# A change to a kernel

A Trainium2 kernel in raw Bass for eight cores. Each change is traced through the code before it is run; then its result is given, and at the end why.

## The inputs

From the reference program:

~~~python
D_MODEL = 1024
BATCH = 8
SEQ = 4096
DEPTH = 1
DA_HEADS = 4
DA_HEAD_DIM = 64
DA_V_DIM = 2 * DA_HEAD_DIM
DA_WIDTH = DA_HEADS * DA_V_DIM
QK_WIDTH = DA_HEADS * 2 * DA_HEAD_DIM
FT_GROUPS = 4
FT_GROUP_DIM = 128
FT_WIDTH = FT_GROUPS * FT_GROUP_DIM
MIX_WIDTH = DA_WIDTH + FT_WIDTH
IN_PROJ_WIDTH = 2 * QK_WIDTH + DA_WIDTH + FT_WIDTH
D_FF = 2816
CONV_WIDTH = 3
Q_BLOCK = 128
EPS = 1e-6
SUBLN_EPS = 1e-5
def setup_inputs(seed: int = 0) -> dict:
    key = jax.random.key(seed)
    ks = jax.random.split(key, 16)
    f32 = jnp.float32
    nrm = lambda k, shape, s: (jax.random.normal(k, shape, f32) * s)
    return {
        "x": jax.random.normal(ks[0], (BATCH, SEQ, D_MODEL), f32),
        "g_mix": 1.0 + nrm(ks[1], (DEPTH, D_MODEL), 0.02),
        "w_in": nrm(ks[2], (DEPTH, D_MODEL, IN_PROJ_WIDTH), D_MODEL ** -0.5),
        "lambda_q1": nrm(ks[3], (DEPTH, DA_HEAD_DIM), 0.1),
        "lambda_k1": nrm(ks[4], (DEPTH, DA_HEAD_DIM), 0.1),
        "lambda_q2": nrm(ks[5], (DEPTH, DA_HEAD_DIM), 0.1),
        "lambda_k2": nrm(ks[6], (DEPTH, DA_HEAD_DIM), 0.1),
        "g_subln": 1.0 + nrm(ks[7], (DEPTH, DA_V_DIM), 0.02),
        "w_ft": nrm(ks[8], (DEPTH, FT_GROUPS, FT_GROUP_DIM, FT_GROUP_DIM), FT_GROUP_DIM ** -0.5),
        "w_out": nrm(ks[9], (DEPTH, MIX_WIDTH, D_MODEL), MIX_WIDTH ** -0.5),
        "g_ffn": 1.0 + nrm(ks[10], (DEPTH, D_MODEL), 0.02),
        "w_up": nrm(ks[11], (DEPTH, D_MODEL, 2 * D_FF), D_MODEL ** -0.5),
        "w_conv": nrm(ks[12], (DEPTH, CONV_WIDTH, 2 * D_FF), CONV_WIDTH ** -0.5),
        "b_conv": nrm(ks[13], (DEPTH, 2 * D_FF), 0.01),
        "w_down": nrm(ks[14], (DEPTH, D_FF, D_MODEL), D_FF ** -0.5),
        "g_final": 1.0 + nrm(ks[15], (D_MODEL,), 0.02),
    }
~~~

## The kernel

This version passes the check below. Parts that the changes do not touch are left out, as marked.

~~~python
import math
from contextlib import ExitStack
import numpy as np
import concourse.bass as bass
import concourse.mybir as mybir
from concourse.bass_utils import run_bass_kernel_spmd
F32 = mybir.dt.float32
BF16 = mybir.dt.bfloat16
F16 = mybir.dt.float16
I32 = mybir.dt.int32
AF = mybir.ActivationFunctionType
ALU = mybir.AluOpType
AX = mybir.AxisListType
S_LEN = 4096
D = 1024
NT = S_LEN // 128
KC = D // 128
NH = 4
DFF = 2816
NCH = DFF // 128
EPS = 1e-6
SUBLN_EPS = 1e-5
LAMBDA_INIT = 0.8 - 0.6 * math.exp(0.0)
SLOPES = [2.0 ** (-8.0 * (h + 1) / NH) for h in range(NH)]
PI_IN = 3.1415925
FT_NORM = 1.0 / math.sqrt(4096.0 * 128.0)
def build_program():
    nc = bass.Bass("TRN2", target_bir_lowering=False, dynamic_dma_scratch_size=8192)
    def dr(n, shp, dt=F32, kind="ExternalInput"):
        return nc.dram_tensor(n, shp, dt, kind=kind).ap()
# ... lines 31 to 44 left out
    wup_s = nc.dram_tensor("wup_s", [NCH, 128, 2 * KC * 128], BF16).ap()
    y_s = nc.dram_tensor("y_s", [64, 128, 512], BF16).ap()
    with ExitStack() as st:
        def sb(name, shape, dt, stack=st):
            return stack.enter_context(nc.sbuf_tensor(name, shape, dt))
        def sem(name):
            return st.enter_context(nc.semaphore(name))
        mixT = sb("mixT", [128, 8, S_LEN], BF16)
        ident = sb("ident", [128, 128], BF16)
        gsub = sb("gsub", [128, 128], F32)
        wcv = sb("wcv", [128, 4, 2 * NCH], F32)
        lams = sb("lams", [128, 8], F32)
        nbias = sb("nbias", [128, 1], F32)
        pt = st.enter_context(nc.psum_tensor("pt", [128, 1024], BF16))
        pa = st.enter_context(nc.psum_tensor("pa", [128, 1024], F32))
        pb = st.enter_context(nc.psum_tensor("pb", [128, 1024], F32))
        pc = st.enter_context(nc.psum_tensor("pc", [128, 1536], F32))
        win_sb = mixT[:, 0:4, :].rearrange("p a (b n) -> p (a b) n", n=2048)
        s_iota0, s_const, s_lam, s_lame = sem("w_iota"), sem("w_const"), sem("w_lam"), sem("w_lame")
        s_wupc, s_wcv = sem("w_upcast"), sem("w_conv")
        N_CONST = 5 * 16
        with ExitStack() as phab:
            QT = sb("QT", [128, NH, S_LEN], BF16, phab)
            KT = sb("KT", [128, NH, S_LEN], BF16, phab)
            VA = sb("VA", [128, NT, NH, 129], BF16, phab)
            with ExitStack() as ph:
                NX = 3
                xt = [sb("xt%d" % i, [128, D], F32, ph) for i in range(NX)]
                xn = [sb("xn%d" % i, [128, D], BF16, ph) for i in range(2)]
                junk = sb("junkA", [128, D], BF16, ph)
                ssq = sb("ssqA", [128, 4], F32, ph)
                gmix = sb("gmix", [128, D], F32, ph)
                iota_i = sb("iota_i", [128, 128], I32, ph)
                lamt = sb("lamt", [128, 4, 64], F32, ph)
                hT = [sb("hT%d" % i, [128, KC, 512], BF16, ph) for i in range(2)]
                s_x = [sem("a_x%d" % i) for i in range(NX)]
                s_win = [sem("a_win%d" % i) for i in range(4)]
# ... lines 82 to 86 left out
                NSP = NT // 4
                def on_scalar(oi):
                    return oi < 8 and oi % 2 == 0
                def evicted(n):
                    sp, oi = divmod(n, 12)
                    if on_scalar(oi):
                        return s_evA, 4 * sp + oi // 2 + 1
                    return s_evD, 8 * sp + (oi // 2 + 1 if oi < 8 else oi - 8 + 5)
                def a_sync(e):
                    def load_x(t):
                        if t >= NX:
                            e.wait_ge(s_xn, t - NX + 1)
                        e.dma_start(out=xt[t % NX][:], in_=x_d[t * 128:(t + 1) * 128, :]).then_inc(s_x[t % NX], 16)
# ... lines 100 to 102 left out
                    load_x(2)
                    e.dma_start(out=gsub[:], in_=gsub_d.partition_broadcast(128)).then_inc(s_const, 16)
                    for i, ld in enumerate((lq1_d, lk1_d, lq2_d, lk2_d)):
                        e.dma_start(out=lamt[:, i, :], in_=ld.partition_broadcast(128)).then_inc(s_const, 16)
                    for t in range(3, NT):
                        load_x(t)
                def a_pool(e):
                    e.iota(iota_i[:], pattern=[[1, 128]], base=0, channel_multiplier=-1).then_inc(s_iota0, 1)
                    wsrc = win_d.rearrange("(k p) n -> p k n", p=128)
                    for q, c0 in ((2, 1024), (0, 0), (1, 512), (3, 1536)):
                        e.dma_start(out=win_sb[:, :, c0:c0 + 512], in_=wsrc[:, :, c0:c0 + 512]).then_inc(s_win[q], 16)
                    e.memset(VA[:, :, :, 128:129], 1.0)
                    usrc = wup_d.rearrange("(k p) (a i c) -> k a p i c", p=128, a=2, c=128)
                    udst = wup_s.rearrange("i p (a k c) -> k a p i c", a=2, k=KC)
                    e.wait_ge(s_xn, 4)
                    for kc in range(KC):
                        for a in range(2):
                            e.dma_start(out=udst[kc, a], in_=usrc[kc, a]).then_inc(s_wupc, 16)
                def a_tensor(e):
                    e.wait_ge(s_ident, 1)
                    for sp in range(NSP + 1):
                        for tt in range(4):
                            t = sp * 4 + tt
                            if sp < NSP:
# ... lines 127 to 129 left out
                                for kc in range(KC):
                                    ins = e.transpose(pt[:, kc * 128:(kc + 1) * 128], xn[t % 2][:, kc * 128:(kc + 1) * 128], ident[:])
                                ins.then_inc(s_tr, 1)
                            if sp > 0:
                                hs = (sp - 1) % 2
                                for oi in range(tt * 3, tt * 3 + 3):
# ... lines 136 to 138 left out
                                    if oi == 0:
                                        e.wait_ge(s_hT, 4 * sp)
                                    if sp == 1 and oi % 4 == 0:
                                        e.wait_ge(s_win[(0, 1, 3)[oi // 4]], 16)
                                    if n >= 3:
                                        e.wait_ge(*evicted(n - 3))
                                    for kc in range(KC):
                                        ins = e.matmul(pc[:, bank * 512:(bank + 1) * 512], lhsT=win_sb[:, kc, col0:col0 + 128], rhs=hT[hs][:, kc, :], start=(kc == 0), stop=(kc == KC - 1))
                                    ins.then_inc(s_proj, 1)
                            if sp < NSP:
                                pv = pa if t % 2 == 0 else pb
# ... lines 150 to 154 left out
                                for kc in range(KC):
                                    ins = e.matmul(pv[:, 0:512], lhsT=hT[sp % 2][:, kc, tt * 128:(tt + 1) * 128], rhs=win_sb[:, kc, 1024:1536], start=(kc == 0), stop=(kc == KC - 1))
                                ins.then_inc(s_v, 1)
                def a_scalar(e):
                    def statistics(t):
                        c = t % 4
                        e.wait_ge(s_x[t % NX], 16 * (t // NX + 1))
                        if t >= 4:
                            e.wait_ge(s_xn, t - 3)
                        e.activation(out=junk[:], in_=xt[t % NX][:], func=AF.Square, accum_out=ssq[:, c:c + 1]).then_inc(s_sq, 1)
                        e.wait_ge(s_var, t + 1)
                        e.activation(out=ssq[:, c:c + 1], in_=ssq[:, c:c + 1], func=AF.Ln).then_inc(s_ln, 1)
                        e.wait_ge(s_ln, t + 1)
                        e.activation(out=ssq[:, c:c + 1], in_=ssq[:, c:c + 1], func=AF.Exp, scale=-0.5).then_inc(s_rstd, 1)
                    statistics(0)
                    for sp in range(NSP + 1):
                        for tt in range(4):
                            t = sp * 4 + tt
                            if t + 1 < NT:
                                statistics(t + 1)
                            if sp < NSP:
                                e.wait_ge(s_tr, t + 1)
                                if tt == 0 and sp >= 2:
                                    e.wait_ge(s_proj, 12 * (sp - 1))
                                e.activation(out=hT[sp % 2][:, :, tt * 128:(tt + 1) * 128], in_=pt[:].rearrange("p (k n) -> p k n", k=KC), func=AF.Copy).then_inc(s_hT, 1)
                            if sp > 0:
                                for oi in range(tt * 3, tt * 3 + 3):
                                    n = (sp - 1) * 12 + oi
                                    if on_scalar(oi):
                                        e.wait_ge(s_proj, n + 1)
                                        dst = (QT, KT)[oi // 4]
                                        e.activation(out=dst[:, oi % 4, (sp - 1) * 512:sp * 512], in_=pc[:, n % 3 * 512:(n % 3 + 1) * 512], func=AF.Copy).then_inc(s_evA, 1)
                    e.wait_ge(s_lam, 4)
                    e.activation(out=lams[:, 2:4], in_=lams[:, 0:2], func=AF.Exp).then_inc(s_lame, 1)
                def a_vector(e):
                    def scaled(t):
                        c = t % 4
                        e.wait_ge(s_sq, t + 1)
                        e.tensor_scalar(out=ssq[:, c:c + 1], in0=ssq[:, c:c + 1], scalar1=1.0 / D, scalar2=EPS, op0=ALU.mult, op1=ALU.add).then_inc(s_var, 1)
                        e.wait_ge(s_rstd, t + 1)
                        if t >= 2:
                            e.wait_ge(s_tr, t - 1)
                        e.scalar_tensor_tensor(out=xn[t % 2][:], in0=xt[t % NX][:], scalar=ssq[:, c:c + 1], in1=gmix[:], op0=ALU.mult, op1=ALU.mult).then_inc(s_xn, 1)
                    e.memset(nbias[:], -PI_IN)
                    e.wait_ge(s_iota0, 1)
                    e.tensor_single_scalar(out=ident[:], in_=iota_i[:], scalar=0, op=ALU.is_equal).then_inc(s_ident, 1)
                    e.wait_ge(s_gm, 16)
                    scaled(0)
                    for sp in range(NSP + 1):
                        for tt in range(4):
                            t = sp * 4 + tt
                            if t + 1 < NT:
                                scaled(t + 1)
                            if sp > 0:
                                for oi in range(tt * 3, tt * 3 + 3):
                                    n = (sp - 1) * 12 + oi
                                    if not on_scalar(oi):
                                        e.wait_ge(s_proj, n + 1)
                                        src = pc[:, n % 3 * 512:(n % 3 + 1) * 512]
                                        cols = slice((sp - 1) * 512, sp * 512)
                                        dst = QT[:, oi % 4, cols] if oi < 4 else KT[:, oi % 4, cols] if oi < 8 else mixT[:, 4 + oi % 4, cols]
                                        e.tensor_copy(out=dst, in_=src).then_inc(s_evD, 1)
                            if sp < NSP:
                                e.wait_ge(s_v, t + 1)
                                pv = pa if t % 2 == 0 else pb
                                e.tensor_copy(out=VA[:, t, :, 0:128], in_=pv[:, 0:512].rearrange("p (h v) -> p h v", h=NH)).then_inc(s_vev, 1)
                    e.wait_ge(s_const, N_CONST)
                    e.tensor_scalar(out=gsub[:], in0=gsub[:], scalar1=1.0 - LAMBDA_INIT, scalar2=None, op0=ALU.mult)
                    e.tensor_tensor(out=lamt[:, 0, :], in0=lamt[:, 0, :], in1=lamt[:, 1, :], op=ALU.mult).then_inc(s_lam, 1)
                    e.tensor_tensor(out=lamt[:, 2, :], in0=lamt[:, 2, :], in1=lamt[:, 3, :], op=ALU.mult).then_inc(s_lam, 1)
                    e.wait_ge(s_lam, 1)
                    e.reduce_sum(out=lams[:, 0:1], in_=lamt[:, 0, :], axis=AX.X).then_inc(s_lam, 1)
                    e.wait_ge(s_lam, 2)
                    e.reduce_sum(out=lams[:, 1:2], in_=lamt[:, 2, :], axis=AX.X).then_inc(s_lam, 1)
                    e.wait_ge(s_lame, 1)
                    e.scalar_tensor_tensor(out=lams[:, 4:5], in0=lams[:, 3:4], scalar=-LAMBDA_INIT, in1=lams[:, 2:3], op0=ALU.add, op1=ALU.subtract)
                with nc.Block(no_gpsimd_drain=True) as block:
                    block.sync(a_sync)
                    block.gpsimd(a_pool)
                    block.tensor(a_tensor)
                    block.scalar(a_scalar)
                    block.vector(a_vector)
            with ExitStack() as ph:
                Rcol = sb("Rcol", [128, 60], I32, ph)
                colb = sb("colb", [128, NH, 60], F32, ph)
                R2 = sb("R2", [128, 4], I32, ph)
                R2f = sb("R2f", [128, 4], F32, ph)
                fpm = sb("fpm", [128, NH, 2, 4], F32, ph)
                Qr = sb("Qr", [128, 512], F32, ph)
                Qi = sb("Qi", [128, 512], I32, ph)
                Ti = sb("Ti", [128, 512], I32, ph)
                Tf = sb("Tf", [128, 512], F32, ph)
                Bt = sb("Bt", [128, 4, 512], F16, ph)
                ident16 = sb("ident16", [128, 128], F16, ph)
                Eb = sb("Eb", [128, 3, 2, 512], BF16, ph)
                Oul = sb("Oul", [128, 2, 3, 387], F32, ph)
                num = sb("num", [128, 8, 129], F32, ph)
                rden = sb("rden", [128, 8], F32, ph)
                Pn = sb("Pn", [128, 8, 128], F32, ph)
                o_t = sb("o_t", [128, 4, 128], F32, ph)
                junkB = sb("junkB", [128, 4, 128], F32, ph)
                ssb = sb("ssb", [128, 4], F32, ph)
                on_t = sb("on_t", [128, 4, 128], BF16, ph)
                s_iota, s_tabD, s_fpm = sem("b_iota"), sem("b_tabD"), sem("b_fpm")
                s_Ti, s_Tf, s_Bt = sem("b_Ti"), sem("b_Tf"), sem("b_Bt")
                s_qk, s_exp, s_av, s_avb = sem("b_qk"), sem("b_exp"), sem("b_av"), sem("b_avb")
                s_oev, s_num, s_nrm = sem("b_oev"), sem("b_num"), sem("b_nrm")
                s_ot, s_ss, s_var, s_ln, s_rstd = sem("b_ot"), sem("b_ss"), sem("b_var"), sem("b_ln"), sem("b_rstd")
# ... lines 263 to 268 left out
                inr_steps_of = {h: [si for si, (_, h_, r, kt) in enumerate(steps) if h_ == h and 0 <= kt - 4 * r <= 3] for h in range(NH)}
                def group_of(n, r, kt):
                    return groups_before[n] + (1 if r > 0 and kt >= 4 * r else 0)
                def closes(r, kt):
                    return kt == 4 * r - 1 or kt == NT - 1
                def acc_ap(idx):
                    o0 = (idx // 3) * 512 + (idx % 3) * 129
                    return pc[:, o0:o0 + 129]
                def oul(t, idx):
                    return Oul[:, t, idx // 3, (idx % 3) * 129:(idx % 3) * 129 + 129]
                def b_sync(e):
                    e.dma_start(out=wcv[:, 0:3, :], in_=wconv_d.rearrange("t (c p) -> p t c", p=128), allow_slow_non_contiguous=True).then_inc(s_wcv, 16)
                    e.dma_start(out=wcv[:, 3, :], in_=bconv_d.rearrange("(c p) -> p c", p=128), allow_slow_non_contiguous=True).then_inc(s_wcv, 16)
                def b_pool(e):
                    e.iota(Rcol[:], pattern=[[128, 60]], base=-28 * 128 - 256, channel_multiplier=1)
                    e.iota(R2[:], pattern=[[128, 4]], base=-256, channel_multiplier=1)
                    e.iota(Qi[:], pattern=[[1, 512]], base=-256, channel_multiplier=0).then_inc(s_iota, 1)
                    for h in range(NH):
                        for a in range(4):
                            if h * 4 + a >= 1:
                                e.wait_ge(s_Tf, 4 * (h * 4 + a - 1) + 1)
                            e.iota(Ti[:], pattern=[[-1, 512]], base=128 * a, channel_multiplier=1).then_inc(s_Ti, 1)
                def b_tensor(e):
                    def qk(si):
                        n, h, r, kt = steps[si]
                        a = kt - 4 * r
                        inr = 0 <= a <= 3
                        ps = pa if si % 2 == 0 else pb
                        if si >= 2:
                            e.wait_ge(s_exp, si - 1)
                        for c in range(2):
                            ins = e.matmul(ps[:, c * 512:(c + 1) * 512], lhsT=KT[c * 64:(c + 1) * 64, h, kt * 128:(kt + 1) * 128], rhs=QT[c * 64:(c + 1) * 64, h, r * 512:(r + 1) * 512], start=True, stop=not inr)
                        if inr:
                            e.wait_ge(s_Bt, 4 * (h + 1))
                            for c in range(2):
                                ins = e.matmul(ps[:, c * 512:(c + 1) * 512], lhsT=ident16[:], rhs=Bt[:, a, :], start=False, stop=True)
                        ins.then_inc(s_qk, 1)
                    def av(si):
                        n, h, r, kt = steps[si]
                        g = group_of(n, r, kt)
                        opens = kt == 0 or kt == 4 * r
                        e.wait_ge(s_exp, si + 1)
                        for c in range(2):
                            for j in range(4):
                                idx = c * 4 + j
                                if opens and idx % 3 == 0 and g >= 1:
                                    e.wait_ge(s_oev, 3 * (g - 1) + idx // 3 + 1)
                                ins = e.matmul(acc_ap(idx), lhsT=Eb[:, si % 3, c, j * 128:(j + 1) * 128], rhs=VA[:, kt, h, :], start=(opens and idx % 3 == 0), stop=(closes(r, kt) and idx in (2, 5, 7)))
                                if closes(r, kt) and idx in (2, 5):
                                    ins.then_inc(s_avb, 1)
                        ins.then_inc(s_av, 1)
                    def turn(m):
                        e.wait_ge(s_on, 4 * (m + 1))
                        if m >= 1:
                            e.wait_ge(s_mix, m)
                        for j in range(4):
                            ins = e.transpose(pt[:, j * 128:(j + 1) * 128], on_t[:, j, :], ident[:])
                        ins.then_inc(s_tr, 1)
                    qk(0)
                    qk(1)
                    for si, (n, h, r, kt) in enumerate(steps):
                        if si + 2 < len(steps):
                            qk(si + 2)
                        av(si)
                        if kt == 26 and n >= 1:
                            turn(n - 1)
                    turn(len(blocks) - 1)
                def b_scalar(e):
                    e.wait_ge(s_tabD, 3)
                    for h in range(NH):
                        for q in range(2):
                            ins = e.activation(out=fpm[:, h, q, :], in_=R2f[:], func=AF.Exp, scale=SLOPES[h] * (1 if q == 0 else -1))
                    ins.then_inc(s_fpm, 1)
                    e.wait_ge(s_tabD, 3 + 3 * NH)
                    def rstd(m):
                        e.wait_ge(s_var, m + 1)
                        e.activation(out=ssb[:], in_=ssb[:], func=AF.Ln).then_inc(s_ln, 1)
                        e.wait_ge(s_ln, m + 1)
                        e.activation(out=ssb[:], in_=ssb[:], func=AF.Exp, scale=-0.5).then_inc(s_rstd, 1)
                    for si, (n, h, r, kt) in enumerate(steps):
                        a = kt - 4 * r
                        ps = pa if si % 2 == 0 else pb
                        e.wait_ge(s_qk, si + 1)
                        if si >= 3:
                            e.wait_ge(s_av, si - 2)
                        e.activation(out=Eb[:, si % 3, :, :].rearrange("p c n -> p (c n)"), in_=ps[:, 0:1024], func=AF.Exp, bias=colb[:, h, a + 28:a + 29], scale=0.125).then_inc(s_exp, 1)
                        if kt == 22 and n >= 1:
                            rstd(n - 1)
                    rstd(len(blocks) - 1)
                def b_vector(e):
                    e.wait_ge(s_iota, 1)
                    e.tensor_copy(out=Qr[:], in_=Qi[:]).then_inc(s_tabD, 1)
                    e.tensor_copy(out=R2f[:], in_=R2[:]).then_inc(s_tabD, 1)
                    e.tensor_copy(out=ident16[:], in_=ident[:]).then_inc(s_tabD, 1)
                    for h in range(NH):
                        e.tensor_scalar(out=colb[:, h, 0:28], in0=Rcol[:, 0:28], scalar1=SLOPES[h], scalar2=None, op0=ALU.mult).then_inc(s_tabD, 1)
                        e.tensor_scalar(out=colb[:, h, 32:60], in0=Rcol[:, 32:60], scalar1=-SLOPES[h], scalar2=None, op0=ALU.mult).then_inc(s_tabD, 1)
                        e.memset(colb[:, h, 28:32], 0.0).then_inc(s_tabD, 1)
                    e.wait_ge(s_tabD, 1)
                    def bias_tables(h):
                        for a in range(4):
                            k = h * 4 + a
                            e.wait_ge(s_Ti, k + 1)
                            if k >= 1:
                                e.wait_ge(s_Bt, k)
                            e.tensor_copy(out=Tf[:], in_=Ti[:]).then_inc(s_Tf, 1)
                            e.wait_ge(s_Tf, 4 * k + 1)
                            e.scalar_tensor_tensor(out=Tf[:], in0=Tf[:], scalar=-1.0, in1=Tf[:], op0=ALU.mult, op1=ALU.max).then_inc(s_Tf, 1)
                            e.wait_ge(s_Tf, 4 * k + 2)
                            e.tensor_tensor(out=Tf[:], in0=Tf[:], in1=Qr[:], op=ALU.add).then_inc(s_Tf, 1)
                            e.wait_ge(s_Tf, 4 * k + 3)
                            e.tensor_scalar(out=Tf[:], in0=Tf[:], scalar1=-8.0 * SLOPES[h], scalar2=None, op0=ALU.mult).then_inc(s_Tf, 1)
                            e.wait_ge(s_Tf, 4 * k + 4)
                            if h >= 1:
                                e.wait_ge(s_qk, inr_steps_of[h - 1][-1] + 1)
                            e.tensor_copy(out=Bt[:, a, :], in_=Tf[:]).then_inc(s_Bt, 1)
                    num_before = [0]
                    for _, r in blocks:
                        num_before.append(num_before[-1] + (16 if r > 0 else 8))
                    def combine(m):
                        h, r = blocks[m]
                        for idx in range(8):
                            e.tensor_scalar(out=num[:, idx, :], in0=oul(0, idx), scalar1=fpm[:, h, 0, idx % 4:idx % 4 + 1], scalar2=None, op0=ALU.mult).then_inc(s_num, 1)
                        if r > 0:
                            for idx in range(8):
                                e.wait_ge(s_num, num_before[m] + idx + 1)
                                e.scalar_tensor_tensor(out=num[:, idx, :], in0=oul(1, idx), scalar=fpm[:, h, 1, idx % 4:idx % 4 + 1], in1=num[:, idx, :], op0=ALU.mult, op1=ALU.add).then_inc(s_num, 1)
                        e.wait_ge(s_num, num_before[m + 1])
                        e.reciprocal(out=rden[:], in_=num[:, :, 128]).then_inc(s_nrm, 1)
                        e.wait_ge(s_nrm, 9 * m + 1)
                        for idx in range(8):
                            e.tensor_scalar(out=Pn[:, idx, :], in0=num[:, idx, 0:128], scalar1=rden[:, idx:idx + 1], scalar2=None, op0=ALU.mult).then_inc(s_nrm, 1)
                        e.wait_ge(s_nrm, 9 * (m + 1))
                        e.scalar_tensor_tensor(out=o_t[:], in0=Pn[:, 4:8, :], scalar=lams[:, 4:5], in1=Pn[:, 0:4, :], op0=ALU.mult, op1=ALU.add).then_inc(s_ot, 1)
                        e.wait_ge(s_ot, m + 1)
                        for j in range(4):
                            e.scalar_tensor_tensor(out=junkB[:, j, :], in0=o_t[:, j, :], scalar=1.0, in1=o_t[:, j, :], op0=ALU.mult, op1=ALU.mult, accum_out=ssb[:, j:j + 1]).then_inc(s_ss, 1)
                        e.wait_ge(s_ss, 4 * (m + 1))
                        e.tensor_scalar(out=ssb[:], in0=ssb[:], scalar1=1.0 / 128, scalar2=SUBLN_EPS, op0=ALU.mult, op1=ALU.add).then_inc(s_var, 1)
                    def normalize(m):
                        h, r = blocks[m]
                        e.wait_ge(s_rstd, m + 1)
                        if m >= 1:
                            e.wait_ge(s_tr, m)
                        for j in range(4):
                            e.scalar_tensor_tensor(out=on_t[:, j, :], in0=o_t[:, j, :], scalar=ssb[:, j:j + 1], in1=gsub[:], op0=ALU.mult, op1=ALU.mult).then_inc(s_on, 1)
                        e.wait_ge(s_tr, m + 1)
                        e.tensor_copy(out=mixT[:, h, r * 512:(r + 1) * 512], in_=pt[:, 0:512]).then_inc(s_mix, 1)
                    bias_tables(0)
                    e.wait_ge(s_fpm, 1)
                    for si, (n, h, r, kt) in enumerate(steps):
                        if si + 2 < len(steps) and h + 1 < NH and si + 2 == inr_steps_of[h][-1]:
                            bias_tables(h + 1)
                        if closes(r, kt):
                            g = group_of(n, r, kt)
                            t = 0 if kt == NT - 1 else 1
                            if g >= 1 and kt != NT - 1 and n >= 1:
                                e.wait_ge(s_num, num_before[n])
                            for bk in range(3):
                                w_ = 387 if bk < 2 else 258
                                if bk < 2:
                                    e.wait_ge(s_avb, 2 * g + bk + 1)
                                else:
                                    e.wait_ge(s_av, si + 1)
                                e.tensor_copy(out=Oul[:, t, bk, 0:w_], in_=pc[:, bk * 512:bk * 512 + w_]).then_inc(s_oev, 1)
                            if kt == NT - 1:
                                e.wait_ge(s_oev, 3 * (g + 1))
                        if n >= 1 and kt == 1:
                            combine(n - 1)
                        elif n >= 1 and kt == 26:
                            normalize(n - 1)
                    combine(len(blocks) - 1)
                    normalize(len(blocks) - 1)
                with nc.Block(no_gpsimd_drain=True) as block:
                    block.sync(b_sync)
                    block.gpsimd(b_pool)
                    block.tensor(b_tensor)
                    block.scalar(b_scalar)
                    block.vector(b_vector)
# ... lines 448 to 452 left out
        with ExitStack() as ph:
            NB1 = 64
            YC = 8
            wfs = sb("wfs", [128, 4, 128], F32, ph)
            WC = sb("WC", [128, 256], F32, ph)
            G = sb("G", [128, 4, 256], BF16, ph)
# ... lines 459 to 473 left out
            PH = [sb("PH%d" % i, [128, 16, 128], I32, ph) for i in range(2)]
            MB = sb("MB", [128, NB1, 128], BF16, ph)
# ... lines 476 to 487 left out
            NQ = 64 // YC
# ... lines 489 to 503 left out
            def d_pool(e):
                e.iota(ci[:], pattern=[[1, 128]], base=0, channel_multiplier=0)
                e.iota(part_i[:], pattern=[[0, 1]], base=0, channel_multiplier=1)
                e.iota(row_i[:], pattern=[[1, NB1]], base=0, channel_multiplier=64)
                e.iota(kp_i[:], pattern=[[0, 2], [1, 64]], base=0, channel_multiplier=0)
                e.iota(t2_i[:], pattern=[[1, 64]], base=0, channel_multiplier=0).then_inc(s_iota, 1)
                for c in range(4):
                    e.dma_start(out=Wout[:, 2 * c:2 * c + 2, :], in_=wout_d[c * 256:(c + 1) * 256, :].rearrange("(k p) n -> p k n", p=128)).then_inc(s_wo, 16)
# ... lines 512 to 520 left out
                def step_z(b):
                    ps = pa[:, (b % 2) * 512:(b % 2 + 1) * 512]
                    if b >= 2:
                        e.wait_ge(s_zev, b - 1)
                    for g in range(4):
                        for ri in range(2):
                            ins = e.matmul(ps[ri * 64:(ri + 1) * 64, g * 128:(g + 1) * 128], lhsT=mixT[:, 4 + g, b:S_LEN:64], rhs=G[:, g, ri * 128:(ri + 1) * 128], start=(g == 0), stop=(g == 3))
                    ins.then_inc(s_z, 1)
                def step_y(b):
                    ps = pb[:, (b % 2) * 512:(b % 2 + 1) * 512]
                    if b % 16 == 0:
                        e.wait_ge(s_MB, b // 16 + 1)
                    e.wait_ge(s_zev, b + 1)
                    if b >= 2:
                        e.wait_ge(s_yev, b - 1)
                    e.matmul(ps, lhsT=MB[:, b, :], rhs=Zb[b % 4][:], start=True, stop=True).then_inc(s_y, 1)
# ... lines 537 to 552 left out
            def out_cols(m):
                q, g = divmod(m, 4)
                return mixT[:, 4 + g, :].rearrange("p (kb kq) -> p kb kq", kq=64)[:, :, q * YC:(q + 1) * YC]
            def out_sums(m):
                return pc[:, (m % 3) * 512:(m % 3 + 1) * 512].rearrange("p (k n) -> p n k", k=YC)
# ... lines 558 to 625 left out
        with ExitStack() as ph:
            NX1 = 7
            NB = 8
            HU = 2 * NCH
# ... lines 630 to 644 left out
            HEAD = 5
            up_buf = (pc, pa, pb)
            def fronts_of(b):
                return list(range(4 * b + HEAD, min(4 * b + HEAD + 4, NT)))
            def banks(q):
                return up_buf[q % 3][:, 0:1024].rearrange("p (h n) -> p h n", h=2)
            def f_sync(e):
                def load_wup(n):
                    if n >= 3:
                        e.wait_ge(s_up, 2 * (n - 2))
                    e.dma_start(out=wup[n % 3][:].rearrange("p a k c -> p (a k c)"), in_=wup_s[n % NCH, :, :]).then_inc(s_wup[n % 3], 16)
                def load_x(T):
                    if T >= NX1:
                        e.wait_ge(s_y[T % NX1], 16 * (T // NX1))
                    e.dma_start(out=x1[:, T % NX1, :], in_=x_d[T * 128:(T + 1) * 128, :]).then_inc(s_x[T % NX1], 16)
                def store_y(g):
                    e.wait_ge(s_yn, g + 1)
                    e.dma_start(out=y_d[g * 128:(g + 1) * 128, :], in_=x1[:, g % NX1, :]).then_inc(s_y[g % NX1], 16)
# ... lines 663 to 700 left out
                def turn(T):
                    e.wait_ge(s_xn, T + 1)
                    if T >= 1:
                        e.wait_ge(s_h2T, T)
                    for kc in range(KC):
                        ins = e.transpose(pt[:, kc * 128:(kc + 1) * 128], xn2[T % 2][:, kc * 128:(kc + 1) * 128], ident[:])
                    ins.then_inc(s_tr, 1)
# ... lines 708 to 775 left out
                def transposed(T):
                    e.wait_ge(s_tr, T + 1)
                    e.activation(out=mixT[:, :, T * 128:(T + 1) * 128], in_=pt[:].rearrange("p (k m) -> p k m", k=KC), func=AF.Copy).then_inc(s_h2T, 1)
# ... lines 779 to 788 left out
                def silu(u):
                    e.wait_ge(s_cnv, 4 * u + 2)
                    e.activation(out=tgv[u % 3][:, 0, :, :], in_=tgv[u % 3][:, 0, :, :], func=AF.Silu).then_inc(s_silu, 1)
# ... lines 792 to 819 left out
                def residual(T):
                    pp = pa if T % 2 == 0 else pb
                    xs = x1[:, T % NX1, :]
                    e.wait_ge(s_x[T % NX1], 16 * (T // NX1 + 1))
                    e.wait_ge(s_outp, T + 1)
                    e.tensor_tensor(out=xs, in0=xs, in1=pp[:], op=ALU.add).then_inc(s_x1, 1)
                def normed(T):
                    xs = x1[:, T % NX1, :]
                    c = T % 8
                    e.wait_ge(s_sq, T + 1)
                    e.tensor_scalar(out=ssF[:, c:c + 1], in0=ssF[:, c:c + 1], scalar1=1.0 / D, scalar2=EPS, op0=ALU.mult, op1=ALU.add).then_inc(s_var, 1)
                    e.wait_ge(s_rstd, T + 1)
                    e.scalar_tensor_tensor(out=xn2[T % 2][:], in0=xs, scalar=ssF[:, c:c + 1], in1=gffn[:], op0=ALU.mult, op1=ALU.mult).then_inc(s_xn, 1)
# ... lines 833 to 883 left out
def kernel(**inputs):
    nc = build_program()
    x = np.asarray(inputs["x"], dtype=np.float32)
    B = x.shape[0]
# ... lines 888 to 901 left out
~~~

## The check

Each version is built for the chip and then run in the instruction-level simulator with its race detector on. The run must end, and the outputs must be finite and agree with the reference within bounds. A version can fail by a data race, a semaphore race, a deadlock, NaN or inf, wrong values, a read of memory that it has not written, or a refusal by the build. The simulator fills memory that was never written with NaN and refuses most reads of bytes that still belong to an earlier tile.

## Change 1, to the kernel above

~~~diff
--- before.py
+++ after.py
@@ -67,6 +67,25 @@
             QT = sb("QT", [128, NH, S_LEN], BF16, phab)
             KT = sb("KT", [128, NH, S_LEN], BF16, phab)
             VA = sb("VA", [128, NT, NH, 129], BF16, phab)
+            colb = sb("colb", [128, NH, 60], F32, phab)
+            R2f = sb("R2f", [128, 4], F32, phab)
+            fpm = sb("fpm", [128, NH, 2, 4], F32, phab)
+            D0 = sb("D0", [128, 512], F32, phab)
+            Qs = sb("Qs", [128, 512], F32, phab)
+            Tf = sb("Tf", [128, 512], F32, phab)
+            Bt = sb("Bt", [128, 4, 512], F16, phab)
+            ident16 = sb("ident16", [128, 128], F16, phab)
+            s_Qs, s_Tf, s_Bt = sem("b_Qs"), sem("b_Tf"), sem("b_Bt")
+            def bias_tile(e, h, a):
+                k = 4 * h + a
+                e.wait_ge(s_Qs, h + 1)
+                if k >= 1:
+                    e.wait_ge(s_Bt, k)
+                e.tensor_scalar(out=Tf[:], in0=D0[:], scalar1=128.0 * a, scalar2=None, op0=ALU.add).then_inc(s_Tf, 1)
+                e.wait_ge(s_Tf, 2 * k + 1)
+                e.scalar_tensor_tensor(out=Tf[:], in0=Tf[:], scalar=-1.0, in1=Tf[:], op0=ALU.mult, op1=ALU.max).then_inc(s_Tf, 1)
+                e.wait_ge(s_Tf, 2 * k + 2)
+                e.scalar_tensor_tensor(out=Bt[:, a, :], in0=Tf[:], scalar=-8.0 * SLOPES[h], in1=Qs[:], op0=ALU.mult, op1=ALU.add).then_inc(s_Bt, 1)
             with ExitStack() as ph:
                 NX = 3
                 xt = [sb("xt%d" % i, [128, D], F32, ph) for i in range(NX)]
@@ -75,6 +94,10 @@
                 ssq = sb("ssqA", [128, 4], F32, ph)
                 gmix = sb("gmix", [128, D], F32, ph)
                 iota_i = sb("iota_i", [128, 128], I32, ph)
+                Qi = sb("Qi", [128, 512], I32, ph)
+                Rcol = sb("Rcol", [128, 60], I32, ph)
+                R2 = sb("R2", [128, 4], I32, ph)
+                s_iotaB, s_pre, s_D0 = sem("a_iotaB"), sem("a_pre"), sem("a_D0")
                 lamt = sb("lamt", [128, 4, 64], F32, ph)
                 hT = [sb("hT%d" % i, [128, KC, 512], BF16, ph) for i in range(2)]
                 s_x = [sem("a_x%d" % i) for i in range(NX)]
@@ -112,6 +135,9 @@
                     for q, c0 in ((2, 1024), (0, 0), (1, 512), (3, 1536)):
                         e.dma_start(out=win_sb[:, :, c0:c0 + 512], in_=wsrc[:, :, c0:c0 + 512]).then_inc(s_win[q], 16)
                     e.memset(VA[:, :, :, 128:129], 1.0)
+                    e.iota(Rcol[:], pattern=[[128, 60]], base=-28 * 128 - 256, channel_multiplier=1)
+                    e.iota(R2[:], pattern=[[128, 4]], base=-256, channel_multiplier=1)
+                    e.iota(Qi[:], pattern=[[1, 512]], base=-256, channel_multiplier=0).then_inc(s_iotaB, 1)
                     usrc = wup_d.rearrange("(k p) (a i c) -> k a p i c", p=128, a=2, c=128)
                     udst = wup_s.rearrange("i p (a k c) -> k a p i c", a=2, k=KC)
                     e.wait_ge(s_xn, 4)
@@ -172,6 +198,14 @@
                             t = sp * 4 + tt
                             if t + 1 < NT:
                                 statistics(t + 1)
+                            if t == 20:
+                                e.wait_ge(s_lam, 4)
+                                e.activation(out=lams[:, 2:4], in_=lams[:, 0:2], func=AF.Exp).then_inc(s_lame, 1)
+                            if t == 21:
+                                e.wait_ge(s_pre, 1)
+                                for h in range(NH):
+                                    for q in range(2):
+                                        e.activation(out=fpm[:, h, q, :], in_=R2f[:], func=AF.Exp, scale=SLOPES[h] * (1 if q == 0 else -1))
                             if sp < NSP:
                                 e.wait_ge(s_tr, t + 1)
                                 if tt == 0 and sp >= 2:
@@ -184,8 +218,6 @@
                                         e.wait_ge(s_proj, n + 1)
                                         dst = (QT, KT)[oi // 4]
                                         e.activation(out=dst[:, oi % 4, (sp - 1) * 512:sp * 512], in_=pc[:, n % 3 * 512:(n % 3 + 1) * 512], func=AF.Copy).then_inc(s_evA, 1)
-                    e.wait_ge(s_lam, 4)
-                    e.activation(out=lams[:, 2:4], in_=lams[:, 0:2], func=AF.Exp).then_inc(s_lame, 1)
                 def a_vector(e):
                     def scaled(t):
                         c = t % 4
@@ -195,6 +227,35 @@
                         if t >= 2:
                             e.wait_ge(s_tr, t - 1)
                         e.scalar_tensor_tensor(out=xn[t % 2][:], in0=xt[t % NX][:], scalar=ssq[:, c:c + 1], in1=gmix[:], op0=ALU.mult, op1=ALU.mult).then_inc(s_xn, 1)
+                    def constants(part):
+                        if part == 0:
+                            e.wait_ge(s_iotaB, 1)
+                            e.tensor_copy(out=R2f[:], in_=R2[:]).then_inc(s_pre, 1)
+                            e.tensor_copy(out=ident16[:], in_=ident[:])
+                            e.tensor_scalar(out=Qs[:], in0=Qi[:], scalar1=-8.0 * SLOPES[0], scalar2=None, op0=ALU.mult).then_inc(s_Qs, 1)
+                        elif 1 <= part <= NH:
+                            h = part - 1
+                            e.tensor_scalar(out=colb[:, h, 0:28], in0=Rcol[:, 0:28], scalar1=SLOPES[h], scalar2=None, op0=ALU.mult)
+                            e.tensor_scalar(out=colb[:, h, 32:60], in0=Rcol[:, 32:60], scalar1=-SLOPES[h], scalar2=None, op0=ALU.mult)
+                            e.memset(colb[:, h, 28:32], 0.0)
+                        elif part == 5:
+                            e.wait_ge(s_pre, 1)
+                            e.tensor_scalar(out=D0[:], in0=Qi[:], scalar1=-1.0, scalar2=R2f[:, 0:1], op0=ALU.mult, op1=ALU.add).then_inc(s_D0, 1)
+                        elif 6 <= part <= 9:
+                            e.wait_ge(s_D0, 1)
+                            bias_tile(e, 0, part - 6)
+                        elif part == 10:
+                            e.wait_ge(s_const, N_CONST)
+                            e.tensor_scalar(out=gsub[:], in0=gsub[:], scalar1=1.0 - LAMBDA_INIT, scalar2=None, op0=ALU.mult)
+                            e.tensor_tensor(out=lamt[:, 0, :], in0=lamt[:, 0, :], in1=lamt[:, 1, :], op=ALU.mult).then_inc(s_lam, 1)
+                            e.tensor_tensor(out=lamt[:, 2, :], in0=lamt[:, 2, :], in1=lamt[:, 3, :], op=ALU.mult).then_inc(s_lam, 1)
+                        elif part == 11:
+                            e.wait_ge(s_lam, 2)
+                            e.reduce_sum(out=lams[:, 0:1], in_=lamt[:, 0, :], axis=AX.X).then_inc(s_lam, 1)
+                            e.reduce_sum(out=lams[:, 1:2], in_=lamt[:, 2, :], axis=AX.X).then_inc(s_lam, 1)
+                        elif part == 16:
+                            e.wait_ge(s_lame, 1)
+                            e.scalar_tensor_tensor(out=lams[:, 4:5], in0=lams[:, 3:4], scalar=-LAMBDA_INIT, in1=lams[:, 2:3], op0=ALU.add, op1=ALU.subtract)
                     e.memset(nbias[:], -PI_IN)
                     e.wait_ge(s_iota0, 1)
                     e.tensor_single_scalar(out=ident[:], in_=iota_i[:], scalar=0, op=ALU.is_equal).then_inc(s_ident, 1)
@@ -205,6 +266,7 @@
                             t = sp * 4 + tt
                             if t + 1 < NT:
                                 scaled(t + 1)
+                            constants(4 * sp + tt - 8)
                             if sp > 0:
                                 for oi in range(tt * 3, tt * 3 + 3):
                                     n = (sp - 1) * 12 + oi
@@ -218,16 +280,6 @@
                                 e.wait_ge(s_v, t + 1)
                                 pv = pa if t % 2 == 0 else pb
                                 e.tensor_copy(out=VA[:, t, :, 0:128], in_=pv[:, 0:512].rearrange("p (h v) -> p h v", h=NH)).then_inc(s_vev, 1)
-                    e.wait_ge(s_const, N_CONST)
-                    e.tensor_scalar(out=gsub[:], in0=gsub[:], scalar1=1.0 - LAMBDA_INIT, scalar2=None, op0=ALU.mult)
-                    e.tensor_tensor(out=lamt[:, 0, :], in0=lamt[:, 0, :], in1=lamt[:, 1, :], op=ALU.mult).then_inc(s_lam, 1)
-                    e.tensor_tensor(out=lamt[:, 2, :], in0=lamt[:, 2, :], in1=lamt[:, 3, :], op=ALU.mult).then_inc(s_lam, 1)
-                    e.wait_ge(s_lam, 1)
-                    e.reduce_sum(out=lams[:, 0:1], in_=lamt[:, 0, :], axis=AX.X).then_inc(s_lam, 1)
-                    e.wait_ge(s_lam, 2)
-                    e.reduce_sum(out=lams[:, 1:2], in_=lamt[:, 2, :], axis=AX.X).then_inc(s_lam, 1)
-                    e.wait_ge(s_lame, 1)
-                    e.scalar_tensor_tensor(out=lams[:, 4:5], in0=lams[:, 3:4], scalar=-LAMBDA_INIT, in1=lams[:, 2:3], op0=ALU.add, op1=ALU.subtract)
                 with nc.Block(no_gpsimd_drain=True) as block:
                     block.sync(a_sync)
                     block.gpsimd(a_pool)
@@ -235,19 +287,8 @@
                     block.scalar(a_scalar)
                     block.vector(a_vector)
             with ExitStack() as ph:
-                Rcol = sb("Rcol", [128, 60], I32, ph)
-                colb = sb("colb", [128, NH, 60], F32, ph)
-                R2 = sb("R2", [128, 4], I32, ph)
-                R2f = sb("R2f", [128, 4], F32, ph)
-                fpm = sb("fpm", [128, NH, 2, 4], F32, ph)
-                Qr = sb("Qr", [128, 512], F32, ph)
-                Qi = sb("Qi", [128, 512], I32, ph)
-                Ti = sb("Ti", [128, 512], I32, ph)
-                Tf = sb("Tf", [128, 512], F32, ph)
-                Bt = sb("Bt", [128, 4, 512], F16, ph)
-                ident16 = sb("ident16", [128, 128], F16, ph)
                 Eb = sb("Eb", [128, 3, 2, 512], BF16, ph)
-                Oul = sb("Oul", [128, 2, 3, 387], F32, ph)
+                Oul = sb("Oul", [128, 3, 3, 387], F32, ph)
                 num = sb("num", [128, 8, 129], F32, ph)
                 rden = sb("rden", [128, 8], F32, ph)
                 Pn = sb("Pn", [128, 8, 128], F32, ph)
@@ -255,8 +296,6 @@
                 junkB = sb("junkB", [128, 4, 128], F32, ph)
                 ssb = sb("ssb", [128, 4], F32, ph)
                 on_t = sb("on_t", [128, 4, 128], BF16, ph)
-                s_iota, s_tabD, s_fpm = sem("b_iota"), sem("b_tabD"), sem("b_fpm")
-                s_Ti, s_Tf, s_Bt = sem("b_Ti"), sem("b_Tf"), sem("b_Bt")
                 s_qk, s_exp, s_av, s_avb = sem("b_qk"), sem("b_exp"), sem("b_av"), sem("b_avb")
                 s_oev, s_num, s_nrm = sem("b_oev"), sem("b_num"), sem("b_nrm")
                 s_ot, s_ss, s_var, s_ln, s_rstd = sem("b_ot"), sem("b_ss"), sem("b_var"), sem("b_ln"), sem("b_rstd")
@@ -279,15 +318,6 @@
                 def b_sync(e):
                     e.dma_start(out=wcv[:, 0:3, :], in_=wconv_d.rearrange("t (c p) -> p t c", p=128), allow_slow_non_contiguous=True).then_inc(s_wcv, 16)
                     e.dma_start(out=wcv[:, 3, :], in_=bconv_d.rearrange("(c p) -> p c", p=128), allow_slow_non_contiguous=True).then_inc(s_wcv, 16)
-                def b_pool(e):
-                    e.iota(Rcol[:], pattern=[[128, 60]], base=-28 * 128 - 256, channel_multiplier=1)
-                    e.iota(R2[:], pattern=[[128, 4]], base=-256, channel_multiplier=1)
-                    e.iota(Qi[:], pattern=[[1, 512]], base=-256, channel_multiplier=0).then_inc(s_iota, 1)
-                    for h in range(NH):
-                        for a in range(4):
-                            if h * 4 + a >= 1:
-                                e.wait_ge(s_Tf, 4 * (h * 4 + a - 1) + 1)
-                            e.iota(Ti[:], pattern=[[-1, 512]], base=128 * a, channel_multiplier=1).then_inc(s_Ti, 1)
                 def b_tensor(e):
                     def qk(si):
                         n, h, r, kt = steps[si]
@@ -330,16 +360,10 @@
                         if si + 2 < len(steps):
                             qk(si + 2)
                         av(si)
-                        if kt == 26 and n >= 1:
+                        if kt == 28 and n >= 1:
                             turn(n - 1)
                     turn(len(blocks) - 1)
                 def b_scalar(e):
-                    e.wait_ge(s_tabD, 3)
-                    for h in range(NH):
-                        for q in range(2):
-                            ins = e.activation(out=fpm[:, h, q, :], in_=R2f[:], func=AF.Exp, scale=SLOPES[h] * (1 if q == 0 else -1))
-                    ins.then_inc(s_fpm, 1)
-                    e.wait_ge(s_tabD, 3 + 3 * NH)
                     def rstd(m):
                         e.wait_ge(s_var, m + 1)
                         e.activation(out=ssb[:], in_=ssb[:], func=AF.Ln).then_inc(s_ln, 1)
@@ -352,36 +376,16 @@
                         if si >= 3:
                             e.wait_ge(s_av, si - 2)
                         e.activation(out=Eb[:, si % 3, :, :].rearrange("p c n -> p (c n)"), in_=ps[:, 0:1024], func=AF.Exp, bias=colb[:, h, a + 28:a + 29], scale=0.125).then_inc(s_exp, 1)
-                        if kt == 22 and n >= 1:
+                        if kt == (25 if r == 3 else 22) and n >= 1:
                             rstd(n - 1)
                     rstd(len(blocks) - 1)
                 def b_vector(e):
-                    e.wait_ge(s_iota, 1)
-                    e.tensor_copy(out=Qr[:], in_=Qi[:]).then_inc(s_tabD, 1)
-                    e.tensor_copy(out=R2f[:], in_=R2[:]).then_inc(s_tabD, 1)
-                    e.tensor_copy(out=ident16[:], in_=ident[:]).then_inc(s_tabD, 1)
-                    for h in range(NH):
-                        e.tensor_scalar(out=colb[:, h, 0:28], in0=Rcol[:, 0:28], scalar1=SLOPES[h], scalar2=None, op0=ALU.mult).then_inc(s_tabD, 1)
-                        e.tensor_scalar(out=colb[:, h, 32:60], in0=Rcol[:, 32:60], scalar1=-SLOPES[h], scalar2=None, op0=ALU.mult).then_inc(s_tabD, 1)
-                        e.memset(colb[:, h, 28:32], 0.0).then_inc(s_tabD, 1)
-                    e.wait_ge(s_tabD, 1)
                     def bias_tables(h):
+                        e.wait_ge(s_qk, inr_steps_of[h - 1][-1] + 1)
+                        e.wait_ge(s_Bt, 4 * h)
+                        e.tensor_scalar(out=Qs[:], in0=Qs[:], scalar1=SLOPES[h] / SLOPES[h - 1], scalar2=None, op0=ALU.mult).then_inc(s_Qs, 1)
                         for a in range(4):
-                            k = h * 4 + a
-                            e.wait_ge(s_Ti, k + 1)
-                            if k >= 1:
-                                e.wait_ge(s_Bt, k)
-                            e.tensor_copy(out=Tf[:], in_=Ti[:]).then_inc(s_Tf, 1)
-                            e.wait_ge(s_Tf, 4 * k + 1)
-                            e.scalar_tensor_tensor(out=Tf[:], in0=Tf[:], scalar=-1.0, in1=Tf[:], op0=ALU.mult, op1=ALU.max).then_inc(s_Tf, 1)
-                            e.wait_ge(s_Tf, 4 * k + 2)
-                            e.tensor_tensor(out=Tf[:], in0=Tf[:], in1=Qr[:], op=ALU.add).then_inc(s_Tf, 1)
-                            e.wait_ge(s_Tf, 4 * k + 3)
-                            e.tensor_scalar(out=Tf[:], in0=Tf[:], scalar1=-8.0 * SLOPES[h], scalar2=None, op0=ALU.mult).then_inc(s_Tf, 1)
-                            e.wait_ge(s_Tf, 4 * k + 4)
-                            if h >= 1:
-                                e.wait_ge(s_qk, inr_steps_of[h - 1][-1] + 1)
-                            e.tensor_copy(out=Bt[:, a, :], in_=Tf[:]).then_inc(s_Bt, 1)
+                            bias_tile(e, h, a)
                     num_before = [0]
                     for _, r in blocks:
                         num_before.append(num_before[-1] + (16 if r > 0 else 8))
@@ -392,7 +396,7 @@
                         if r > 0:
                             for idx in range(8):
                                 e.wait_ge(s_num, num_before[m] + idx + 1)
-                                e.scalar_tensor_tensor(out=num[:, idx, :], in0=oul(1, idx), scalar=fpm[:, h, 1, idx % 4:idx % 4 + 1], in1=num[:, idx, :], op0=ALU.mult, op1=ALU.add).then_inc(s_num, 1)
+                                e.scalar_tensor_tensor(out=num[:, idx, :], in0=oul(1 + m % 2, idx), scalar=fpm[:, h, 1, idx % 4:idx % 4 + 1], in1=num[:, idx, :], op0=ALU.mult, op1=ALU.add).then_inc(s_num, 1)
                         e.wait_ge(s_num, num_before[m + 1])
                         e.reciprocal(out=rden[:], in_=num[:, :, 128]).then_inc(s_nrm, 1)
                         e.wait_ge(s_nrm, 9 * m + 1)
@@ -414,16 +418,17 @@
                             e.scalar_tensor_tensor(out=on_t[:, j, :], in0=o_t[:, j, :], scalar=ssb[:, j:j + 1], in1=gsub[:], op0=ALU.mult, op1=ALU.mult).then_inc(s_on, 1)
                         e.wait_ge(s_tr, m + 1)
                         e.tensor_copy(out=mixT[:, h, r * 512:(r + 1) * 512], in_=pt[:, 0:512]).then_inc(s_mix, 1)
-                    bias_tables(0)
-                    e.wait_ge(s_fpm, 1)
                     for si, (n, h, r, kt) in enumerate(steps):
-                        if si + 2 < len(steps) and h + 1 < NH and si + 2 == inr_steps_of[h][-1]:
-                            bias_tables(h + 1)
                         if closes(r, kt):
                             g = group_of(n, r, kt)
-                            t = 0 if kt == NT - 1 else 1
-                            if g >= 1 and kt != NT - 1 and n >= 1:
-                                e.wait_ge(s_num, num_before[n])
+                            if kt == NT - 1:
+                                t = 0
+                                if n >= 1:
+                                    e.wait_ge(s_num, num_before[n])
+                            else:
+                                t = 1 + n % 2
+                                if n >= 2:
+                                    e.wait_ge(s_num, num_before[n - 1])
                             for bk in range(3):
                                 w_ = 387 if bk < 2 else 258
                                 if bk < 2:
@@ -431,17 +436,18 @@
                                 else:
                                     e.wait_ge(s_av, si + 1)
                                 e.tensor_copy(out=Oul[:, t, bk, 0:w_], in_=pc[:, bk * 512:bk * 512 + w_]).then_inc(s_oev, 1)
-                            if kt == NT - 1:
-                                e.wait_ge(s_oev, 3 * (g + 1))
-                        if n >= 1 and kt == 1:
+                        if n >= 1 and kt == (4 * r - 1 if r in (1, 2) else 12 if r == 3 else 1):
+                            e.wait_ge(s_oev, 3 * groups_before[n])
                             combine(n - 1)
-                        elif n >= 1 and kt == 26:
+                        if n >= 1 and kt == (28 if r == 3 else 26):
                             normalize(n - 1)
+                        if kt == 14 and n in (8, 15, 24):
+                            bias_tables({8: 1, 15: 2, 24: 3}[n])
+                    e.wait_ge(s_oev, 3 * groups_before[len(blocks)])
                     combine(len(blocks) - 1)
                     normalize(len(blocks) - 1)
                 with nc.Block(no_gpsimd_drain=True) as block:
                     block.sync(b_sync)
-                    block.gpsimd(b_pool)
                     block.tensor(b_tensor)
                     block.scalar(b_scalar)
                     block.vector(b_vector)
~~~

### Trace

1. Hunks in diff order.
 - phab scope: adds colb, R2f, fpm, D0, Qs, Tf, Bt, ident16, semaphores s_Qs/s_Tf/s_Bt and the helper `bias_tile`.
 - Phase A scope: Qi, Rcol, R2; semaphores s_iotaB, s_pre, s_D0.
 - `a_pool`: three iotas after the VA memset.
 - `a_scalar`: the lams Exp moves to t == 20, the fpm Exps to t == 21; the tail is removed.
 - `a_vector`: `constants(part)` with part = t - 8; the tail is removed.
 - Phase B scope: table tensors and s_iota/s_tabD/s_fpm go; Oul grows to 3 slots; `b_pool` and its registration go.
 - `b_tensor`: `turn(n - 1)` moves from kt 26 to kt 28.
 - `b_scalar`: table work goes; rstd moves to kt 25 when r == 3.
 - `b_vector`: new `bias_tables`, Oul slot 1 + m % 2, new waits, combine at 4r-1, 12 or 1, normalize at 26 (28 for r == 3), bias_tables at kt 14 of n 8, 15, 24.

2. Space in phase A, bytes per partition.
 - Outer: mixT 65536, ident 256, gsub 512, wcv 704, lams 32, nbias 4 = 67044.
 - phab: QT 32768 + KT 32768 + VA 33024 = 98560; new 960 + 16 + 128 + 3*2048 + 4096 + 256 = 11600; together 110160.
 - Phase A: xt 12288, xn 4096, junk 2048, ssq 16, gmix 4096, iota_i 512, Qi 2048, Rcol 240, R2 16, lamt 1024, hT 16384 = 42768.
 - The total is 219972. The Trainium skill's SBUF page gives 224 KiB active less the descriptor scratch; with `dynamic_dma_scratch_size=8192` that is 221184. The margin is about 1,200 bytes, and rounding the few small tiles to 32 bytes costs under 100. It fits on the printed lines; lines 82 to 86 are left out.

3. Are the tables equal to the old ones? Qi = q-256 and R2f[:,0] = p-256, so `D0` = p-q. `bias_tile` forms |128a + p - q|, times -8*slope, plus Qs = -8*slope*(q-256). The old value was (|..| + Qr) * -8*slope, the same. Qs is rescaled by SLOPES[h]/SLOPES[h-1] = 0.25, which is exact. Values agree.

4. Who writes these before the first read? Vector at t=8 (part 0) waits `s_iotaB` 1, which is on the last of three Pool iotas; the Rcol iota is two earlier in the same FIFO, and each core handles its own partitions in order. R2f is written with `s_pre`; D0 and Scalar's fpm wait it. D0 carries `s_D0`, waited in parts 6 to 9. Tf has s_Tf 2k+1, 2k+2, and its reuse waits s_Bt k. Every dependent pair has a wait. colb, fpm and ident16 are read only after the block ends.

5. Can phase A stall? Part 10 (t=18) sets s_lam to 2, part 11 (t=19) waits 2 and brings it to 4. Scalar at t=20 waits 4 and raises s_lame; Vector waits that at t=24. Scalar reaching t=20 needs `scaled(21)` from Vector's iteration 20, itself past part 11. The five constant DMAs stand on the sync queue before `load_x(3)`. No cycle.

6. Oul reuse. Slot 1 + n%2 was last read by combine(n-2); the close waits `s_num` num_before[n-1], the count after combine(n-2). Slot 0 waits num_before[n], after combine(n-1), which precedes kt 31 in every block (kt 1, 3, 7 or 12). combine(n-1) first waits `s_oev` 3*groups_before[n], all evictions of earlier blocks. Closed.

7. bias_tables placement. The block order is in left-out lines 263 to 268. The wait `s_qk` on the previous head's last in-range step protects Bt against overwriting whatever the order; whether it can also stall is not decidable from print, so nothing rests on it.

8. Does moving `turn` to kt 28 while normalize stays at kt 26 close a cycle? Take a block with r = 7 and n >= 1. Rows run 0..7 (4096/512), and each of four heads has one, so at least three have n >= 1.
 - `closes(7, kt)` holds at kt 27 and kt 31.
 - `opens` holds at kt 0 and kt 28.
 - For kt 28, group_of gives groups_before[n] + 1 = g, so av(kt 28) waits `s_oev` 3*(g-1) + 1 before its first matmul. That increment comes only from Vector's eviction at step kt 27 of this same block.

9. Vector in that block: at step kt 26 the condition `kt == (28 if r == 3 else 26)` holds, so it runs `normalize(n - 1)`. That multiplies into on_t, raises s_on to 4n, and then executes `e.wait_ge(s_tr, m + 1)` with m = n-1, so s_tr >= n. Step kt 27 with its evictions is behind this wait in Vector's own instruction stream.

10. PE in that block: at the step kt 28 it runs qk(si+2), then `av(si)`, and only afterwards `if kt == 28 and n >= 1: turn(n - 1)`, which increments s_tr to n. So turn(n-1) is behind av(kt 28). av(kt 28) waits for the eviction of kt 27; that eviction is behind normalize(n-1); normalize(n-1) waits for turn(n-1). The cycle closes: PE waits s_oev, Vector waits s_tr.

11. Could s_tr already be high enough? Before this block turns 0..n-2 have run, giving s_tr = n-1, one short. The declaration of phase B's s_tr is in the left-out lines; if it were phase A's counter, already at 32, the old normalize would read pt with no order against its transposes, so the passing kernel needs a fresh count. In the old code turn came after av(kt 26), before the opening at kt 28, so no such cycle existed.

12. Other rows: r = 6 closes at kt 23, evicted before normalize at 26, and opens at 24; r = 3 closes at 11. For r = 1..6 PE reaches kt 28 without needing Vector beyond kt 26. For r = 0 there is no middle group. Only r = 7 is caught. Scalar's rstd at kt 22 or 25 needs combine at kt 12 or earlier, which holds.

13. Weighing: values, table ordering and Oul reuse close on printed waits, and the space sum leaves about 1.2 KB. The r = 7 cycle between `e.wait_ge(s_oev, ...)` in av at kt 28 and `e.wait_ge(s_tr, m + 1)` in normalize at kt 26 is independent of timing. The forecast is that PE and Vector stop for ever in the first r = 7 block with n >= 1.

Verdict before the run: it deadlocks (chance of passing: 3 in 100).

### Result

The version deadlocked.

~~~text
DeadlockException: Deadlock detected!
simulate(): machine quiescent with 5 timeline(s) still parked — deadlock:
  Core 0: PE waits for DVE, DVE waits for PE.
  Core 0: PE is stuck at I-5660 (EventSemaphore, just before kernel.py:346): b_oev (Sem137) is 39 and must be >= 40. DVE I-19145 (TensorCopy, kernel.py:438) would add 1, but comes 4 instructions after I-19141, where DVE is stuck; 140 more instructions would add to it.
  Core 0: DVE is stuck at I-19141 (EventSemaphore, just before kernel.py:420): b_tr (Sem146) is 6 and must be >= 7. PE I-5676 (Matmult, kernel.py:355) would add 1, but comes 16 instructions after I-5660, where PE is stuck; 25 more instructions would add to it.
  Core 0: ACT is stuck at I-16291 (EventSemaphore, just before kernel.py:378): b_qk (Sem133) is 255 and must be >= 256. PE I-5682 (Matmult, kernel.py:334) would add 1, but comes 22 instructions after I-5660, where PE is stuck; 768 more instructions would add to it.
  Core 0: SP is stuck at I-20857 (EventSemaphore, just before kernel.py:496): barrier_Pool_Activation_PE_DVE_SP_release (Sem97) is 0 and must be >= 1. PL I-20859 (EventSemaphore, just before kernel.py:511) would add 4, but comes 1 instruction after I-20858, where PL is stuck; 2 more instructions would add to it.
  Core 0: PL is stuck at I-20858 (EventSemaphore, just before kernel.py:511): barrier_Pool_Activation_PE_DVE_SP_gather (Sem96) is 1 and must be >= 4. ACT I-20850 (EventSemaphore, just after kernel.py:371) would add 1, but comes 2409 instructions after I-16291, where ACT is stuck; 10 more instructions would add to it.
~~~

## Trying a fix

Steps 8 to 10 found this cycle. At n = 7, r = 7, PE at kt 28 needs b_oev 40 (39 stands), and DVE's normalize(6) needs b_tr 7 (6 stands). The repair must run turn before the kt 28 opening, only where r is 7.

~~~diff
--- before.py
+++ after.py
@@ -361,5 +361,5 @@
                             qk(si + 2)
                         av(si)
-                        if kt == 28 and n >= 1:
+                        if kt == (27 if r == 7 else 28) and n >= 1:
                             turn(n - 1)
                     turn(len(blocks) - 1)
~~~

At kt 27, `turn(n - 1)` needs only s_on from normalize at kt 26 and the earlier s_mix, so Vector can then evict kt 27 before PE opens kt 28. Every block still turns exactly once, and no tile or count grows. Other rows have no opening at kt 28. The remaining risk is a later fault hidden by the stop; the printed Oul and table waits close, so passing is likely. Chance of passing: 91 in 100.

The patched version passed the check.

The run confirms that with `turn` at kt 27 for r = 7 the program ends, with no hidden second fault; it was not run on a chip. The patch cures the fault. It gives up one step of the later `turn` in those rows. "must run turn before the kt 28 opening" is too strict: `normalize` at kt 28 for r = 7, behind the kt 27 eviction, would break the cycle too. "only where r is 7" is not required either: the other rows with n >= 1 have no opening at kt 28, so `turn` at kt 27 would close no cycle there. The block order is left out of the print. That the stopped block has r = 7 follows from the printed code, since only r = 7 opens a group behind kt 26.

## Why change 1 failed

The deciding rule comes from the code: each stream stops at its own wait, and two streams stop for good when each increment lies behind the other's wait. Before change 1, `turn` stood at kt 26, ahead of the opening at kt 28, and that order protected these lines.

A chip would hang too: the Trainium skill's page on hangs lists unsatisfiable semaphore waits as a cause. That is not run.

The trace in hindsight. The forecast of a deadlock was right. Steps 8 to 11 decided it, and they hold.

Recounted: step 2's 219972 bytes, limit of about 216 KiB and margin of about 1,200 hold on the printed lines.

Steps 7 and 11 rested partly on left-out lines: the block order and the declaration of `s_tr`. The message shows a fresh count for phase B, which settles step 11. Step 7's doubt about a stall in `bias_tables` is settled by the patched version, which keeps those calls and passes. The trace named no second fault, and the patched version shows none.

To carry over. When an instruction whose increment another engine awaits is moved later in its own stream, list the waits between its old and new place for every row value. A wait there may need work that the other engine does only after its wait for the moved increment.
